# A change to a kernel

A Trainium2 kernel in Tile for eight cores. Each change is traced through the code before it is run; then its result is given, and at the end why.

## The inputs

From the reference program:

~~~python
D_MODEL = 1024
BATCH = 1
SEQ = 256
DEPTH = 2
N_MIXERS = 3
D_FF = 2816
RMS_EPS = 1e-6
S5_WIDTH = D_MODEL
S5_GROUP = 16
S5_GROUPS = S5_WIDTH // S5_GROUP
S5_STATE = 64
S5_CHUNK = 128
S5_DT_MIN = 1e-3
S5_DT_MAX = 1e-1
SB_HEAD_DIM = 64
SB_HEADS = D_MODEL // SB_HEAD_DIM
SB_BLOCK = 128
LRU_WIDTH = D_MODEL
LRU_BLOCK_WIDTH = 256
LRU_BLOCKS = LRU_WIDTH // LRU_BLOCK_WIDTH
LRU_CONV = 4
LRU_C = 8.0
N_S5 = len(range(0, DEPTH, N_MIXERS))
N_SB = len(range(1, DEPTH, N_MIXERS))
N_LRU = len(range(2, DEPTH, N_MIXERS))
kernel_name = "hybrid_s5_stickbreak_rglru_macaron"
~~~

The reference program's inputs, by name, type and shape, before any split over the cores:

~~~text
x: bfloat16 [1, 256, 1024]
ffn1_norm: bfloat16 [2, 1024]
ffn1_w_in: bfloat16 [2, 1024, 5632]
ffn1_w_out: bfloat16 [2, 2816, 1024]
mix_norm: bfloat16 [2, 1024]
ffn2_norm: bfloat16 [2, 1024]
ffn2_w_in: bfloat16 [2, 1024, 5632]
ffn2_w_out: bfloat16 [2, 2816, 1024]
final_norm: bfloat16 [1024]
s5_w_in: bfloat16 [1, 1024, 1024]
s5_lam_re: bfloat16 [1, 64, 64]
s5_lam_im: bfloat16 [1, 64, 64]
s5_log_dt: bfloat16 [1, 64]
s5_b_re: bfloat16 [1, 64, 64, 16]
s5_b_im: bfloat16 [1, 64, 64, 16]
s5_c_re: bfloat16 [1, 64, 16, 64]
s5_c_im: bfloat16 [1, 64, 16, 64]
s5_d: bfloat16 [1, 1024]
s5_w_out: bfloat16 [1, 1024, 2048]
sb_w_qkv: bfloat16 [1, 1024, 3072]
sb_w_out: bfloat16 [1, 1024, 1024]
lru_w_in: bfloat16 [0, 1024, 2048]
lru_conv_w: bfloat16 [0, 4, 1024]
lru_conv_b: bfloat16 [0, 1024]
lru_w_a: bfloat16 [0, 4, 256, 256]
lru_b_a: bfloat16 [0, 4, 256]
lru_w_x: bfloat16 [0, 4, 256, 256]
lru_b_x: bfloat16 [0, 4, 256]
lru_lambda: bfloat16 [0, 1024]
lru_w_out: bfloat16 [0, 1024, 1024]
~~~

## The kernel

This version passes the check below. Parts that the changes do not touch are left out, as marked.

~~~python
import math
from concourse import mybir
import concourse.bass as bass
AF = mybir.ActivationFunctionType
ALU = mybir.AluOpType
AX = mybir.AxisListType
BF = mybir.dt.bfloat16
F32 = mybir.dt.float32
ALL = ("core_a", "core_b", "hbm")
D = 1024
EPS = 1e-6
HT = 128
NEG = -1.0e30
MAGIC = 12582912.0
E_ = mybir.EngineType
ENG = {E_.PE, E_.SP, E_.DVE, E_.Activation, E_.Pool}
def input_shard_spec():
    return {
        "x": (None, None, ALL),
        "ffn1_norm": (None, ALL),
        "ffn2_norm": (None, ALL),
        "mix_norm": (None, ALL),
# ... lines 23 to 36 left out
def kernel(tc, ins, outs):
    nc = tc.nc
    out = outs[0]
    DEP = mybir.DependencyInfo(mybir.DependencyClass.Sync, mybir.DependencyReason.DATA)
    def after(later, earlier):
        if earlier is not None:
            tc.add_manual_dep(later.ins, earlier.ins.name, DEP, reason="pace loads")
    with tc.sbuf_pool(name="cst", bufs=1) as cp, tc.sbuf_pool(name="wrk", bufs=2) as wp, tc.psum_pool(
        name="ps", bufs=1
    ) as pp, tc.manual_schedule(engines=ENG):
        def sb(shape, dt, name):
            return cp.tile(shape, dt, name=name)
        def tmp(shape, dt, name, bufs=2):
            return wp.tile(shape, dt, name=name, tag=name, bufs=bufs)
        def big(shape, name):
            n = math.prod(shape[1:])
            t = wp.tile([128, 264], F32, name=name, tag="big", bufs=11)[:, :n]
            if len(shape) == 3:
                return t.rearrange("p (a b) -> p a b", a=shape[1])
            if len(shape) == 4:
                return t.rearrange("p (a b c) -> p a b c", a=shape[1], b=shape[2])
            return t
        def ps_mm(shape=(128, 2, 128), dt=F32):
            return pp.tile(list(shape), dt, name="mm", tag="mm", bufs=3)
        def ps_pt(shape=(128, 4, 128), dt=F32):
            return pp.tile(list(shape), dt, name="pt", tag="pt", bufs=2)
        def ps_sm(shape=(128, 128), dt=F32):
            return pp.tile(list(shape), dt, name="sm", tag="sm", bufs=2)
        def ps_st(shape=(128, 128), dt=F32):
            return pp.tile(list(shape), dt, name="st", tag="st", bufs=1)
# ... lines 67 to 104 left out
        dum = sb([128, 1], F32, "dum")
        def table(func):
            nc.scalar.activation(out=dum[:], in_=nhalf[:], func=func)
        def warm(ps, n, w=512):
            for _ in range(n):
                nc.tensor.matmul(ps[:, 0:w], lhsT=dz[:, 0:128], rhs=dz[:, 0:w], start=True, stop=True)
# ... lines 111 to 126 left out
        def ld_win(i, g, h):
            w, _, l = wsrc[i]
            return nc.sync.dma_start(
                out=win[i][:, g, 4 * h : 4 * h + 4, :],
                in_=w[l, 512 * h : 512 * h + 512, bass.ds(pid * 352 + 2816 * g, 352)].rearrange("(k p) f -> p k f", p=128),
            )
        def ld_wout(i, part):
            _, w, l = wsrc[i]
            if part == 0:
                return nc.sync.dma_start(
                    out=wout[i][:, 0:2, :], in_=w[l, 0:256, :].rearrange("(k p) f -> p k f", p=128)
                )
            return nc.sync.dma_start(out=wout[i][0:96, 2, :], in_=w[l, 256:352, :])
        def ld_cols(dst, src):
            return nc.sync.dma_start(out=dst, in_=src.rearrange("(k p) f -> p k f", p=128))
        def loads_ffn(i):
            return [(lambda g=g, h=h: ld_win(i, g, h)) for g in range(2) for h in range(2)] + [
                (lambda p=p: ld_wout(i, p)) for p in range(2)
            ]
# ... lines 146 to 152 left out
        BL = sb([128, 2, 4, 4, 2, 16], BF, "p_BL")
        WX = sb([128, 2, 4, 4, 128], BF, "p_WX")
# ... lines 155 to 163 left out
        def small_b():
            with nc.allow_non_contiguous_dma(reason="small"):
                for t, n in ((cre, "s5_c_re"), (cim, "s5_c_im")):
                    nc.gpsimd.dma_start(
                        out=t[:], in_=ins[n][0].rearrange("g h s -> (g h) s").unsqueeze(1).broadcast_to([128, 2, 64])
                    )
        def small_c():
            with nc.allow_non_contiguous_dma(reason="small"):
                nc.sync.dma_start(out=bre[:], in_=ins["s5_b_re"][0].rearrange("(k g) s h -> (g s) k h", g=2))
                nc.sync.dma_start(out=bim[:], in_=ins["s5_b_im"][0].rearrange("(k g) s h -> (g s) k h", g=2))
# ... lines 174 to 197 left out
        def pool_consts1():
            nc.gpsimd.memset(WX[:, 1].rearrange("p b c d -> p (b c d)"), 0.0)
        def pool_consts2():
            nc.gpsimd.affine_select(
                out=mk[:], in_=ones[:, 0:8], compare_op=ALU.is_ge, fill=0.0, base=0, pattern=[[-16, 8]], channel_multiplier=1
            )
            nc.gpsimd.affine_select(
                out=mk[:], in_=mk[:], compare_op=ALU.is_ge, fill=0.0, base=15, pattern=[[16, 8]], channel_multiplier=-1
            )
            nc.gpsimd.memset(dec[:], 0.0)
        def gains():
            nc.vector.tensor_copy(gf[:, 0:2], gb1[:])
            nc.vector.tensor_copy(gf[:, 2:8], gb[:, 2:8])
            nc.vector.tensor_scalar(gh[:], gf[:], 0.5, None, ALU.mult)
        queue = []
        def ld_s5wout(v):
            return ld_cols(s5wout[:, v], ins["s5_w_out"][0, :, bass.ds(pid * 128 + D * v, 128)])
# ... lines 215 to 218 left out
        queue += loads_ffn(3)
        def pace(gate, n):
            for _ in range(n):
                if queue:
                    after(queue.pop(0)(), gate)
# ... lines 224 to 226 left out
        ) as cc:
            sems = list(cc.sems)
            def allgather(dst, src):
                sem = sems.pop(0)
                inc = cc.remote_dma_broadcast_einops(dst, src, remote_sem=sem, repeat="R p f -> S p R f")
                cc.wait_inc(sem, inc, acquire=[dst])
            def alltoall(dst, src):
                sem = sems.pop(0)
                inc = cc.remote_dma_broadcast_einops(dst, src, remote_sem=sem, rearrange="R p S f -> S p R f")
                cc.wait_inc(sem, inc, acquire=[dst])
# ... lines 237 to 240 left out
            sqs = [None, None]
            def fin_a(s, dve=False):
                sq = tmp([128, HT], BF, "sq")
                if dve:
                    nc.vector.tensor_tensor(out=sq[:], in0=hP[s][:], in1=hP[s][:], op=ALU.mult)
                else:
                    nc.scalar.activation(out=sq[:], in_=hP[s][:], func=AF.Square)
                sqs[s] = sq
            def fin_b(s, name):
                st = ps_st()
                nc.tensor.matmul(st[:, 0:1], lhsT=sqs[s][:], rhs=onesb[:], start=True, stop=True)
                ms = sb([128, 1], F32, f"ms_{name}_{s}")
                i = nc.vector.tensor_copy(ms[:], st[:, 0:1])
                allgather(rs[name, s][:], ms[:])
                return i
            def fin_c(s, gnext):
                if gnext is not None:
                    t = tmp([128, HT], F32, "hgP", 4)
                    nc.scalar.activation(out=t[:], in_=hP[s][:], func=AF.Copy, scale=gf[:, gnext : gnext + 1])
                    hgP[s] = t
            def stats(s, name, dt=BF):
                a = tmp([128, 1], F32, "st_a", 4)
                nc.vector.tensor_reduce(out=a[:], in_=rs[name, s][:, :, 0], op=ALU.add, axis=AX.X)
                b = tmp([128, 1], F32, "st_b", 4)
                nc.vector.tensor_scalar(b[:], a[:], 1.0 / D, EPS, ALU.mult, ALU.add)
                r = tmp([128, 1], dt, "rstd" if dt == F32 else "rstdb", 4)
                nc.gpsimd.tensor_tensor(out=r[:], in0=b[:], in1=nhalf[:], op=ALU.pow)
                rstd[s] = r
            def bcast_mm(s, st=None):
                st = st or ps_st()
                nc.tensor.matmul(
                    st[:],
                    lhsT=rstd[s][:].broadcast_to([128, 128]),
                    rhs=(identf if rstd[s].dtype == F32 else identb)[:],
                    start=True,
                    stop=True,
                )
                return st
            def bcast_r(s, st=None, act=False):
                st = st or bcast_mm(s)
                t = tmp([128, HT], F32, "rb", 4)
                if act:
                    nc.scalar.copy(t[:], st[:])
                else:
                    nc.vector.tensor_copy(t[:], st[:])
                rb[s] = t
            class FFN:
                def __init__(self, i, src, name, gcur, gnext, tiles=None):
                    self.i, self.src, self.name, self.gcur, self.gnext = i, src, name, gcur, gnext
                    self.tiles = tiles or {}
                    self.act = [None, None]
                    self.part = {}
                def mm(self, s, c, gs=(0, 1), ks=range(8)):
                    m = 128 if c < 2 else 96
                    if (s, c) not in self.tiles:
                        self.tiles[s, c] = ps_mm() if c < 2 else (ps_mm((128, 128)), ps_sm())
                    ps = self.tiles[s, c]
                    hall = rx[self.src, s]
                    for g in gs:
                        o_ = ps[g][:m] if type(ps) is tuple else ps[:m, g, :]
                        for k in ks:
                            nc.tensor.matmul(
                                o_,
                                lhsT=win[self.i][:, g, k, 128 * c : 128 * c + m],
                                rhs=hall[:, k, :],
                                start=k == 0,
                                stop=k == 7,
                                skip_group_check=True,
                            )
                def ev_a(self, s, c, mid=None):
                    if self.act[s] is None:
                        self.act[s] = tmp([128, 3, HT], BF, "act", 3)
                    m = 128 if c < 2 else 96
                    tv = tmp([128, 2, HT], BF, "tv", 4)
                    ps = self.tiles[s, c]
                    sl = tmp([128, HT], BF, "sl", 4)
                    def silu():
                        nc.scalar.activation(out=sl[:m], in_=tv[:m, 0, :], func=AF.Silu)
                    if c < 2:
                        nc.vector.tensor_tensor(
                            out=tv[:m], in0=ps[:m], in1=rb[s][:m].unsqueeze(1).broadcast_to([m, 2, HT]), op=ALU.mult
                        )
                        silu()
                    else:
                        for g in range(2):
                            i_ = ps[g][:m] if type(ps) is tuple else ps[:m, g, :]
                            nc.vector.tensor_tensor(out=tv[:m, g], in0=i_, in1=rb[s][:m], op=ALU.mult)
                            if g == 0:
                                silu()
                                if mid:
                                    mid()
                    self.part[s, c] = (sl, tv)
                def ev_b(self, s, c):
                    m = 128 if c < 2 else 96
                    sl, tv = self.part[s, c]
                    nc.vector.tensor_tensor(out=self.act[s][:m, c, :], in0=sl[:m], in1=tv[:m, 1, :], op=ALU.mult)
                def out(self, s, mid=None, act_all=False, hook=None, pts=None, midj=3):
                    snd = tmp([128, 8, HT], BF, "psend", 2)
                    pts = pts or [ps_pt((128, 2, 128)), ps_pt((128, 2, 128)), ps_mm(), ps_mm()]
                    def om(j, ks):
                        for k in ks:
                            kk = 128 if k < 2 else 96
                            nc.tensor.matmul(
                                pts[j // 2][:, j % 2, :],
                                lhsT=wout[self.i][:kk, k, 128 * j : 128 * j + 128],
                                rhs=self.act[s][:kk, k, :],
                                start=(k == 0 and j % 2 == 0),
                                stop=k == 2,
                                skip_group_check=True,
                            )
                    for k in (0, 1):
                        for j in (0, 2, 4, 6, 1, 3, 5, 7):
                            om(j, (k,))
                            if k == 1 and j == midj and mid:
                                mid()
                    last = None
                    for b in range(4):
                        om(2 * b, (2,))
                        om(2 * b + 1, (2,))
                        o_ = snd[:, 2 * b : 2 * b + 2, :]
                        if act_all or b != 1:
                            last = nc.scalar.copy(o_, pts[b][:])
                        else:
                            last = nc.vector.tensor_copy(o_, pts[b][:])
                            if hook:
                                hook()
                    alltoall(rx[self.name + "_p", s][:], snd[:])
                    return last
                def sum2(self, s, extra):
                    r = rx[self.name + "_p", s]
                    ps = self.sps = ps_sm()
                    for i, e in enumerate(extra):
                        nc.tensor.matmul(ps[:], lhsT=identb[:], rhs=e[:], start=i == 0, stop=False)
                    for k in range(8):
                        nc.tensor.matmul(ps[:], lhsT=identb[:], rhs=r[:, k, :], start=False, stop=k == 7)
                    return ps
                def send2(self, s, ps):
                    send = tmp([128, HT], BF, "send", 4)
                    nc.vector.tensor_scalar(send[:], ps[:], gh[:, self.gcur : self.gcur + 1], None, ALU.mult)
                    return send
                def sum_t(self, s):
                    r = rx[self.name + "_p", s]
                    ps = ps_sm()
                    for e in hl[s]:
                        nc.tensor.matmul(ps[:], lhsT=e[:], rhs=ident2[:], start=e is hl[s][0], stop=False)
                    for k in range(8):
                        nc.tensor.matmul(ps[:], lhsT=r[:, k, :], rhs=identb[:], start=False, stop=k == 7)
                    junk = tmp([128, HT], BF, "sq")
                    ms = sb([128, 1], F32, f"ms_{self.name}_{s}")
                    i = nc.scalar.activation(out=junk[:], in_=ps[:], func=AF.Square, scale=0.5, accum_out=ms[:])
                    allgather(rs[self.name + "_h", s][:], ms[:])
                    send = tmp([128, HT], BF, "send", 4)
# ... lines 393 to 395 left out
                def sum_h(self, s, dve, mid=None):
                    h = tmp([128, HT], F32, "hP", 4)
                    nc.vector.scalar_tensor_tensor(
                        out=h[:], in0=self.sps[:], scalar=0.5, in1=hP[s][:], op0=ALU.mult, op1=ALU.add
                    )
                    hP[s] = h
                    if mid:
                        mid()
                    fin_a(s, dve)
                def sum_a(self, s, early=False):
                    r = rx[self.name + "_p", s]
                    ps = self.sps = ps_sm()
                    for k in range(8):
                        nc.tensor.matmul(ps[:], lhsT=identb[:], rhs=r[:, k, :], start=k == 0, stop=k == 7)
# ... lines 410 to 420 left out
                    return i
                def sum_b(self, s, dve=False):
                    if not self.early:
                        self.sum_h(s, dve)
                    fin_c(s, self.gnext)
                def first(self, prev_a, prev_b, early=True, pre=False, nostats=False):
                    if not pre:
                        if not nostats:
                            stats(0, self.src)
                        self.mm(0, 0)
                    self.mm(0, 1, (0,))
# ... lines 432 to 435 left out
                    if early:
# ... lines 437 to 440 left out
                        prev_h, prev_c = prev_b
                        self.ev_a(0, 2, prev_h)
                        self.ev_b(0, 2)
                        prev_c()
                    else:
                        prev_a(lambda: (self.ev_b(0, 0), self.ev_b(0, 1)))
                        self.mm(0, 2)
                        prev_h, prev_c = prev_b
                        self.ev_a(0, 2, prev_h)
                        self.ev_b(0, 2)
                        prev_c()
                def rest(self, prev_fin, n, midj=3, sdt=BF):
                    pace(self.out(0, mid=prev_fin, hook=lambda: stats(1, self.src)), n[0])
                    self.mm(1, 0)
                    self.mm(1, 1, (0,))
                    bcast_r(1)
                    self.mm(1, 1, (1,))
                    self.ev_a(1, 0)
                    self.ev_a(1, 1)
                    self.sum_a(0)
                    self.ev_b(1, 0)
                    self.ev_b(1, 1)
                    self.mm(1, 2)
                    self.ev_a(1, 2, lambda: self.sum_h(0, False))
                    self.ev_b(1, 2)
                    fin_c(0, self.gnext)
                    nm = self.name + "_h"
                    pace(self.out(1, mid=lambda: fin_b(0, nm), hook=lambda: stats(0, nm, sdt), midj=midj), n[1])
                def rest_last(self, prev_fin, pre):
                    self.out(0, mid=prev_fin, hook=lambda: stats(1, self.src))
                    pre()
                    self.mm(1, 0)
                    self.mm(1, 1, (0,))
                    bcast_r(1)
                    self.mm(1, 1, (1,))
                    self.ev_a(1, 0)
                    self.ev_a(1, 1)
                    self.ev_b(1, 0)
                    self.ev_b(1, 1)
                    self.mm(1, 2, (0,))
                    self.ev_a(1, 2, lambda: (self.sum_t(0), self.mm(1, 2, (1,))))
                    self.ev_b(1, 2)
                    self.out(1)
                def tail_fin(self, n):
                    i = fin_b(1, self.name + "_h")
                    pace(i, n)
                    return i
            S = {}
            def s5_setup_pre():
                V = nc.vector
                t1 = sb([128, 4], F32, "p_t1")
                t2 = sb([128, 4], F32, "p_t2")
                inv = sb([128, 4], F32, "p_inv")
                V.tensor_tensor(out=t1[:], in0=lre[:], in1=lre[:], op=ALU.mult)
                V.tensor_tensor(out=t2[:], in0=lim[:], in1=lim[:], op=ALU.mult)
                V.tensor_tensor(out=t1[:], in0=t1[:], in1=t2[:], op=ALU.add)
                V.reciprocal(inv[:], t1[:])
                ivr = sb([128, 4], F32, "p_ivr")
                ivi = sb([128, 4], F32, "p_ivi")
                V.tensor_tensor(out=ivr[:], in0=lre[:], in1=inv[:], op=ALU.mult)
                V.tensor_tensor(out=ivi[:], in0=lim[:], in1=inv[:], op=ALU.mult)
                S.update(ivr=ivr, ivi=ivi)
            def s5_setup_0():
                V = nc.vector
                dt = sb([128, 4], F32, "p_dt")
                nc.scalar.activation(out=dt[:], in_=ldt[:], func=AF.Exp)
                xr = sb([128, 4], F32, "p_xr")
                xi = sb([128, 4], F32, "p_xi")
                xb = sb([128, 4], F32, "p_xb")
                V.scalar_tensor_tensor(
                    out=xi[:], in0=lim[:], scalar=1.0 / (2 * math.pi), in1=dt[:], op0=ALU.mult, op1=ALU.mult
                )
                V.tensor_tensor(out=xr[:], in0=lre[:], in1=dt[:], op=ALU.mult)
                V.tensor_scalar(xb[:], xi[:], MAGIC, MAGIC, ALU.add, ALU.subtract)
                xm = sb([128, 5, 4], F32, "p_xm")
                V.tensor_tensor(
                    out=xm[:],
                    in0=it[:, 0:5].unsqueeze(2).broadcast_to([128, 5, 4]),
                    in1=xr[:].unsqueeze(1).broadcast_to([128, 5, 4]),
                    op=ALU.mult,
                )
                V.tensor_tensor(out=xi[:], in0=xi[:], in1=xb[:], op=ALU.subtract)
                mag = sb([128, 5, 4], F32, "p_mag")
                nc.scalar.activation(out=mag[:], in_=xm[:], func=AF.Exp)
                a = sb([128, 2, 22, 4], F32, "p_a")
                b = sb([128, 2, 22, 4], F32, "p_b")
                V.tensor_tensor(
                    out=a[:, 0],
                    in0=it[:].unsqueeze(2).broadcast_to([128, 22, 4]),
                    in1=xi[:].unsqueeze(1).broadcast_to([128, 22, 4]),
                    op=ALU.mult,
                )
                V.tensor_scalar(a[:, 1], a[:, 0], 0.25, None, ALU.add)
                V.tensor_scalar(b[:], a[:], MAGIC, MAGIC, ALU.add, ALU.subtract)
                V.tensor_tensor(out=a[:], in0=a[:], in1=b[:], op=ALU.subtract)
                tr = sb([128, 2, 22, 4], F32, "p_tr")
                table(AF.Silu)
                nc.scalar.activation(out=tr[:], in_=a[:], func=AF.Sin, scale=2 * math.pi * (1 - 1e-6))
                S.update(mag=mag, tr=tr)
            def s5_setup_1(part):
                V = nc.vector
                mag, tr, ivr, ivi = S["mag"], S["tr"], S["ivr"], S["ivi"]
                stt = V.scalar_tensor_tensor
                sh = [128, 4, 4]
                if part == 0:
                    lr = S["lr"] = sb([128, 5, 4], F32, "p_lr")
                    li = S["li"] = sb([128, 5, 4], F32, "p_li")
                    V.tensor_tensor(out=lr[:], in0=mag[:], in1=tr[:, 1, 0:5], op=ALU.mult)
                    V.tensor_tensor(out=li[:], in0=mag[:], in1=tr[:, 0, 0:5], op=ALU.mult)
                    t = S["q"] = [sb([128, 4], F32, f"p_q{i}") for i in range(4)]
                    stt(out=t[0][:], in0=lr[:, 1], scalar=-1.0, in1=ivr[:], op0=ALU.add, op1=ALU.mult)
                    stt(out=t[1][:], in0=lr[:, 1], scalar=-1.0, in1=ivi[:], op0=ALU.add, op1=ALU.mult)
                    V.tensor_tensor(out=t[2][:], in0=li[:, 1], in1=ivi[:], op=ALU.mult)
                    V.tensor_tensor(out=t[3][:], in0=li[:, 1], in1=ivr[:], op=ALU.mult)
                    return
                lr, li, t = S["lr"], S["li"], S["q"]
                if part == 1:
                    qr = sb([128, 4], F32, "p_qr")
                    qi = sb([128, 4], F32, "p_qi")
                    V.tensor_tensor(out=qr[:], in0=t[0][:], in1=t[2][:], op=ALU.add)
                    V.tensor_tensor(out=qi[:], in0=t[3][:], in1=t[1][:], op=ALU.subtract)
                    qrb = qr[:].unsqueeze(1).broadcast_to(sh)
                    qib = qi[:].unsqueeze(1).broadcast_to(sh)
                    c = S["c"] = [sb(sh, F32, f"p_c{i}") for i in range(4)]
                    V.tensor_tensor(out=c[0][:], in0=lr[:, 0:4], in1=qrb, op=ALU.mult)
                    V.tensor_tensor(out=c[1][:], in0=li[:, 0:4], in1=qib, op=ALU.mult)
                    V.tensor_tensor(out=c[2][:], in0=lr[:, 0:4], in1=qib, op=ALU.mult)
                    V.tensor_tensor(out=c[3][:], in0=li[:, 0:4], in1=qrb, op=ALU.mult)
                    return
                c = S["c"]
                ber = S["ber"] = sb(sh, F32, "p_ber")
                bei = S["bei"] = sb(sh, F32, "p_bei")
                V.tensor_tensor(out=ber[:], in0=c[0][:], in1=c[1][:], op=ALU.subtract)
                V.tensor_tensor(out=bei[:], in0=c[2][:], in1=c[3][:], op=ALU.add)
            def s5_bb(i):
                sh4 = [128, 4, 4, 16]
                if i == 0:
                    S["bw"] = [big(sh4, f"bb{n}") for n in range(4)]
                a = S["ber" if i in (0, 2) else "bei"][:].unsqueeze(3).broadcast_to(sh4)
                b = (bre if i in (0, 3) else bim)[:].unsqueeze(1).broadcast_to(sh4)
                nc.gpsimd.tensor_tensor(out=S["bw"][i], in0=a, in1=b, op=ALU.mult)
            def s5_setup_2(part):
                V = nc.vector
                w = S["bw"]
                for g in range(2):
                    q = slice(64 * g, 64 * g + 64)
                    if part == 1:
                        V.tensor_tensor(out=BL[q, 0, :, :, g, :], in0=w[0][q], in1=w[1][q], op=ALU.subtract)
                    else:
                        V.tensor_tensor(out=BL[q, 1, :, :, g, :], in0=w[2][q], in1=w[3][q], op=ALU.add)
            def s5_setup_n():
                nc.scalar.activation(out=S["sinp"][:, 1], in_=S["sinp"][:, 0], func=AF.Copy, scale=-1.0)
            def s5_setup_t(part):
                V = nc.gpsimd
                tr, mag = S["tr"], S["mag"]
                shp = [128, 4, 9, 8]
                def A(i):
                    return tr[:, i, 13:22].rearrange("p a k -> p k a").unsqueeze(3).broadcast_to(shp)
                def B(i):
                    return tr[:, i, 5:13].rearrange("p b k -> p k b").unsqueeze(2).broadcast_to(shp)
                def v(x):
                    return x.rearrange("p k (a b) -> p k a b", b=8)
                if part == 0:
                    t = S["te"] = [sb(shp, F32, f"p_e{i}") for i in range(2)]
                    S["cos"] = sb([128, 4, 72], F32, "p_cos")
                    S["sinp"] = sb([128, 2, 4, 72], F32, "p_sinp")
                    V.tensor_tensor(out=t[0][:], in0=A(0), in1=B(1), op=ALU.mult)
                    V.tensor_tensor(out=t[1][:], in0=A(1), in1=B(0), op=ALU.mult)
                    V.tensor_tensor(out=v(S["sinp"][:, 0]), in0=t[0][:], in1=t[1][:], op=ALU.add)
                    return
                t, cos = S.get("te"), S.get("cos")
                if part == 1:
                    V.tensor_tensor(out=t[0][:], in0=A(1), in1=B(1), op=ALU.mult)
                elif part == 2:
                    V.tensor_tensor(out=t[1][:], in0=A(0), in1=B(0), op=ALU.mult)
                elif part == 4:
                    V.tensor_tensor(out=v(cos[:]), in0=t[0][:], in1=t[1][:], op=ALU.subtract)
                else:
                    for j in range(2):
                        V.tensor_copy(
                            dec[:, 4 * j : 4 * j + 4, 1:33], mag[:, 4, :].unsqueeze(2).broadcast_to([128, 4, 32])
                        )
                    S["dec"] = dec
            S["WX"] = WX
            def s5_setup_m():
                par = sb([128, 2], F32, "p_par")
                km = sb([128, 4], F32, "p_km")
                nc.vector.tensor_reduce(out=par[:], in_=mk[:].rearrange("p (k q) -> p q k", q=2), op=ALU.add, axis=AX.X)
                nc.vector.tensor_reduce(out=km[:], in_=mk[:].rearrange("p (k q) -> p k q", q=2), op=ALU.add, axis=AX.X)
                S.update(par=par, km=km)
            wxp = []
            def s5_setup_b(j):
                pt = ps_mm([128, 4, 128], BF)
                for t in range(4):
                    nc.tensor.transpose(pt[:, t, :], BL[:, j, 3 - t].rearrange("p k g h -> p (k g h)"), identb[:])
                S["pc", j] = sb([128, 4, 128], BF, f"p_pc{j}")
                nc.scalar.copy(S["pc", j][:], pt[:])
            def s5_wx(j, k, act=False):
                q = slice(32 * k, 32 * k + 32)
                if act:
                    nc.scalar.copy(WX[q, j, :, k, :], S["pc", j][q])
                else:
                    nc.vector.tensor_copy(WX[q, j, :, k, :], S["pc", j][q])
            def s5_setup_dd():
                dd = sb([128, 128], BF, "p_dd")
                nc.vector.tensor_scalar(dd[:], identb[:], gf[:, 7:8], None, ALU.mult)
                S["dd"] = dd
            cms = []
            def s5_setup_cm(js=(0, 1)):
                for j in js:
                    c = (cre, cim)[j]
                    cm = sb([128, 2, 64], BF, f"p_cm{j}")
                    nc.vector.tensor_tensor(
                        out=cm[:], in0=c[:], in1=S["par"][:].unsqueeze(2).broadcast_to([128, 2, 64]), op=ALU.mult
                    )
                    cms.append(cm)
            def s5_setup_c():
                pt = ps_mm([128, 2, 128], BF)
                for j in range(2):
                    nc.tensor.transpose(pt[:, j, :], cms[j][:].rearrange("p a b -> p (a b)"), identb[:])
                ct = sb([128, 2, 4, 32], BF, "p_CT")
                nc.scalar.copy(ct[:].rearrange("p j a b -> p j (a b)"), pt[:])
                CT = [ct[:, j] for j in range(2)]
                nct = sb([128, 4, 32], BF, "p_nct")
                nc.scalar.activation(out=nct[:], in_=CT[1], func=AF.Copy, scale=-1.0)
                S["CT"], S["nct"] = CT, nct
            def s5_k_mm():
                CT, nct = S["CT"], S["nct"]
                pk = S["pk"] = ps_pt()
                for d in range(4):
                    for j, c in enumerate((CT[0], nct[:])):
                        nc.tensor.matmul(
                            pk[:, d, :],
                            lhsT=BL[:, j, d].rearrange("p k g h -> p (k g h)"),
                            rhs=c.rearrange("p a b -> p (a b)"),
                            start=j == 0,
                            stop=j == 1 and d > 0,
                        )
                    if d == 0:
                        nc.tensor.matmul(pk[:, 0, :], lhsT=identb[:], rhs=S["dd"][:], start=False, stop=True)
            def s5_k_ev():
                KD = S["KD"] = sb([128, 4, 128], BF, "p_KD")
                for k in range(4):
                    m = slice(32 * k, 32 * k + 32)
                    nc.scalar.activation(
                        out=KD[:, :, m], in_=S["pk"][:, :, m], func=AF.Copy, scale=S["km"][:, k : k + 1]
                    )
            def s5_d_ops(h, part, P_):
                CT = S["CT"]
                if "VV" not in S:
                    S["VV"] = sb([128, 2, 4, 4, 32], BF, "p_VV")
                VV = S["VV"]
                sv = [128, 2, 4, 32]
                q = slice(2 * h, 2 * h + 2)
                lrv = S["lr"][:, 2 * h + 1 : 2 * h + 3, :].unsqueeze(3).broadcast_to(sv)
                liv = S["li"][:, 2 * h + 1 : 2 * h + 3, :].unsqueeze(3).broadcast_to(sv)
                ct = [CT[j].unsqueeze(1).broadcast_to(sv) for j in range(2)]
                v = [big(sv, f"vv{i}") for i in range(2)]
                nct = S["nct"][:].unsqueeze(1).broadcast_to(sv)
                a, b = (ct[0], ct[1]) if part == 0 else (nct, ct[0])
                return [
                    lambda: P_.tensor_tensor(out=v[0], in0=lrv, in1=a, op=ALU.mult),
                    lambda: P_.tensor_tensor(out=v[1], in0=liv, in1=b, op=ALU.mult),
                    lambda: P_.tensor_tensor(out=VV[:, part, q], in0=v[0], in1=v[1], op=ALU.subtract),
                ]
            us = [None, None]
            sst = [None, None]
            ws = [None, None]
            ups = [None, None]
            def s5_u_mm(s, src, mid=None):
                hall = rx[src, s]
                ps = ps_sm()
                for k in range(8):
                    if k == 4 and mid:
                        mid()
                    nc.tensor.matmul(ps[:], lhsT=s5win[:, k, :], rhs=hall[:, k, :], start=k == 0, stop=k == 7)
                ups[s] = ps
            def s5_u_ev(s):
                u = tmp([128, 4, 32], BF, "u")
                nc.vector.tensor_tensor(
                    out=u[:].rearrange("p t c -> p c t"),
                    in0=ups[s][:].rearrange("p (c t) -> p c t", t=4),
                    in1=rb[s][:].rearrange("p (c t) -> p c t", t=4),
                    op=ALU.mult,
                )
                us[s] = u
            xis = [None, None]
            pxs = [None, None]
            def s5_x_mm(s):
                u = us[s]
                px = pxs[s] = ps_mm()
                for j in range(2):
                    for k in range(4):
                        for t in range(4):
                            nc.tensor.matmul(
                                px[:, j, 32 * k : 32 * k + 32],
                                lhsT=WX[:, j, t, k, :],
                                rhs=u[:, t, :],
                                start=t == 0,
                                stop=t == 3,
                            )
            def s5_xa(s, mid=None):
                px = pxs[s]
                c0 = 32 * s
                sh = [128, 2, 4, 32]
                cosn = S["cos"][:, :, c0 + 1 : c0 + 33]
                sinn = S["sinp"][:, :, :, c0 + 1 : c0 + 33]
                a = big(sh, "ra")
                b = big(sh, "rbb")
                xi = xis[s] or big([128, 2, 4, 33], "xs")
                pxv = px[:].rearrange("p j (k c) -> p j k c", k=4)
                nc.vector.tensor_tensor(out=a, in0=pxv, in1=cosn.unsqueeze(1).broadcast_to(sh), op=ALU.mult)
                nc.vector.tensor_tensor(out=b, in0=pxv[:, ::-1], in1=sinn, op=ALU.mult)
                if mid:
                    mid()
                if s == 1:
                    nc.vector.tensor_copy(xi[:, :, :, 0], ws[0][:, :, :, 32])
                nc.vector.tensor_tensor(out=xi[:, :, :, 1:33], in0=a, in1=b, op=ALU.add)
                xis[s] = xi
            def s5_xz():
                xis[0] = big([128, 2, 4, 33], "xs")
                nc.vector.memset(xis[0][:, :, :, 0], 0.0)
# ... lines 763 to 788 left out
            def s5_y_k(s):
                u = us[s]
                py = pys[s] = ps_mm([128, 4, 32])
                for d in range(4):
                    nc.tensor.matmul(
                        py[:, d:4, :], lhsT=S["KD"][:, d, :], rhs=u[:, 0 : 4 - d, :], start=d == 0, stop=False, skip_group_check=True
                    )
            def s5_y(s, name):
# ... lines 797 to 881 left out
            def att_v(s, src):
                hall = rx[src, s]
                pv = ps_sm()
                for k in range(8):
                    nc.tensor.matmul(pv[:], lhsT=hall[:, k, :], rhs=wqkv[:, 2, k, :], start=k == 0, stop=k == 7)
                nc.scalar.activation(out=vt[:, s, :], in_=pv[:], func=AF.Copy, scale=rstd[s][:])
            def att_qk_ev(s):
                bcast_r(s)
                q = tmp([128, HT], BF, "qT")
                nc.vector.tensor_tensor(out=q[:], in0=qk[s][:, 0, :], in1=rb[s][:], op=ALU.mult)
                nc.vector.tensor_tensor(
                    out=kT[:, 128 * s : 128 * s + 128], in0=qk[s][:, 1, :], in1=rb[s][:], op=ALU.mult
                )
                qT[s] = q
# ... lines 896 to 901 left out
            def att_m(s):
                nk = 128 * (s + 1)
                for hd in range(2):
                    pl = pls[s, hd] = ps_mm([128, 256])
                    nc.tensor.matmul(
                        pl[:, nk - 128 : nk], lhsT=identb[:], rhs=mneg[:], start=True, stop=False, skip_group_check=True
                    )
# ... lines 909 to 926 left out
            def att_s(s, hd):
                att_p(s, hd)
                att_w(s, hd)
            def att_p(s, hd):
                nk = 128 * (s + 1)
                kp, sg = aw[s, hd]
                P = tmp([128, 256], BF, "P")
                nc.vector.tensor_tensor_scan(
                    P[:, 0:nk][:, ::-1], kp[:, 1 : nk + 1][:, ::-1], zer[:, 0:nk], 1.0, ALU.mult, ALU.add
                )
                aw[s, hd].append(P)
            def att_w(s, hd):
                nk = 128 * (s + 1)
                kp, sg, P = aw[s, hd]
                w = tmp([128, 256], BF, "w", 4)
                nc.vector.tensor_tensor(out=w[:, 0:nk], in0=sg[:, 0:nk], in1=P[:, 0:nk], op=ALU.mult)
                wts[s].append(w)
# ... lines 944 to 974 left out
            def att_out(s, name, gcur, mid=None):
# ... lines 976 to 986 left out
                lastps[0] = ps
            def att_out_b(s, gnext, fc=False, dve=False):
                h = tmp([128, HT], F32, "hP", 4)
                nc.vector.tensor_tensor(out=h[:], in0=lastps[0][:], in1=hP[s][:], op=ALU.add)
                hP[s] = h
                fin_a(s, dve)
                if fc:
                    fin_c(s, gnext)
            def final(s, src):
# ... lines 996 to 1001 left out
                def go(gate):
                    after(nc.sync.dma_start(out=o_[:, na:8], in_=oo[:, na:8]), gate)
                    (nc.sync if s == 0 else nc.scalar).dma_start(out=o_[:, 0:na], in_=oo[:, 0:na])
                return go
            hl = [None, None]
            def hilo(s):
                hi = sb([128, HT], BF, f"hi{s}")
                lo = sb([128, HT], BF, f"lo{s}")
                nc.gpsimd.tensor_copy(hi[:], hP[s][:])
                nc.gpsimd.tensor_tensor(out=lo[:], in0=hP[s][:], in1=hi[:], op=ALU.subtract)
                hl[s] = [hi, lo]
            small_a()
            table(AF.Exp)
            wps = ps_st((128, 512))
            warm(wps, 4)
            nc.vector.memset(BL[:], 0.0)
            nc.vector.memset(WX[:, 0].rearrange("p b c d -> p (b c d)"), 0.0)
            nc.vector.tensor_copy(gx[:], gb1[:, 0:1])
            gl = loads_ffn(0)
            for f in gl[:2]:
                f()
            pts = []
            for s in range(2):
                pt = ps_sm([128, 128], BF)
                nc.tensor.transpose(pt[:], xin[:, s, :], identb[:])
                send = tmp([128, HT], BF, "send", 4)
                snd1 = nc.vector.tensor_scalar(send[:], pt[:], gx[:], None, ALU.mult)
                allgather(rx["x", s][:], send[:])
                pts.append(pt)
            warm(wps, 3)
            x2 = []
            for s in range(2):
                sq = tmp([128, HT], BF, "sq")
                t = sb([128, HT], BF, f"x2_{s}")
                nc.vector.tensor_scalar(t[:], pts[s][:], 2.0, None, ALU.mult)
                nc.vector.scalar_tensor_tensor(out=sq[:], in0=t[:], scalar=0.25, in1=t[:], op0=ALU.mult, op1=ALU.mult)
                sqs[s] = sq
                x2.append(t)
            wps = ps_mm((128, 512))
            for s in range(2):
                ms1 = fin_b(s, "x")
            after(gl[2](), ms1)
            warm(wps, 4)
            gl[3]()
            gl[4]()
            small_c()
            gl[5]()
            small_d()
            ld_cols(s5win[:], ins["s5_w_in"][0])
            ld_s5wout(1)
            pool_consts()
            pool_consts1()
            pool_consts2()
            f0 = FFN(0, "x", "f0", G_MX, G_F2)
            f0.tiles = {(0, c): (ps_pt((128, 2, 128)) if c < 2 else ps_sm((128, 2, 128))) for c in range(3)}
            for c in range(3):
                f0.tiles[1, c] = ps_mm()
            stats(0, "x")
            stats(1, "x")
            small_b()
            s5_setup_pre()
            for c in range(3):
                f0.mm(0, c, (0,))
            s5_setup_0()
            f0.mm(1, 0, (0,))
            f0.mm(1, 1, (0,))
            bc0 = bcast_mm(0)
            f0.mm(1, 2, (0,))
            bc1 = bcast_mm(1, ps_sm())
            bcast_r(0, bc0)
            bcast_r(1, bc1)
            for c in range(3):
                f0.mm(0, c, (1,), range(4))
            for c in range(3):
                f0.mm(0, c, (1,), range(4, 8))
            s5_setup_t(3)
            s5_setup_t(0)
            f0.ev_a(0, 0)
            s5_setup_1(0)
            s5_setup_1(1)
            f0.mm(1, 0, (1,))
            s5_setup_1(2)
            f0.ev_a(0, 1)
            s5_bb(0)
            s5_bb(1)
            s5_bb(2)
            s5_bb(3)
            f0.ev_b(0, 0)
            f0.ev_a(0, 2)
            f0.ev_b(0, 1)
            f0.ev_b(0, 2)
            f0.mm(1, 1, (1,))
            f0.ev_a(1, 0)
            f0.ev_a(1, 1)
            f0.ev_b(1, 0)
            f0.ev_b(1, 1)
            pace(f0.out(0, pts=[ps_pt((128, 2, 128)), ps_pt((128, 2, 128)), ps_sm((128, 2, 128)), ps_sm((128, 2, 128))]), 1)
            gains()
            f0.mm(1, 2, (1,))
            s5_setup_t(1)
            s5_setup_t(2)
            s5_setup_t(4)
            s5_setup_2(1)
            f0.ev_a(1, 2)
            s5_setup_m()
            s5_setup_cm((0,))
            f0.ev_b(1, 2)
            s5_setup_cm((1,))
            s5_setup_2(2)
            f0.out(1, mid=lambda: s5_setup_b(0), midj=3)
            fin_b1 = {}
            fin1 = []
            def f0_sum(s, mid=None):
                ps = f0.sum2(s, [x2[s]])
                sq = tmp([128, HT], BF, "sq")
                nc.scalar.activation(out=sq[:], in_=ps[:], func=AF.Square, scale=0.5)
                sqs[s] = sq
                send = f0.send2(s, ps)
                if mid:
                    mid()
                def fin():
                    fin_b1[s] = fin_b(s, "f0_h")
                    allgather(rx["f0_h", s][:], send[:])
                if s:
                    fin1.append(fin)
                else:
                    fin()
                sqf = tmp([128, HT], F32, "sqf")
                nc.scalar.activation(out=sqf[:], in_=ps[:], func=AF.Copy, scale=0.5)
                hP[s] = sqf
            dv, dp = [], []
            s5_wx(0, 0)
            s5_wx(0, 1)
            f0_sum(0, lambda: s5_setup_b(1))
            s5_wx(0, 2)
            s5_wx(0, 3)
            s5_setup_c()
            dv.extend(s5_d_ops(0, 0, nc.vector))
            dp.extend(s5_d_ops(1, 0, nc.gpsimd) + s5_d_ops(1, 1, nc.gpsimd) + s5_d_ops(0, 1, nc.gpsimd))
            dp.pop(0)()
            s5_wx(1, 0)
            s5_wx(1, 1)
            warm(ps_pt((128, 512)), 3)
            stats(0, "f0_h")
            dp.pop(0)()
            s5_wx(1, 2, True)
            dv.pop(0)()
            s5_wx(1, 3)
            f0_sum(1)
            bcs = {}
            s5_u_mm(0, "f0_h", lambda: (fin1[0](), bcs.update(a=bcast_mm(0, ps_pt((128, 128))))))
            bcast_r(0, bcs["a"])
            s5_u_ev(0)
            s5_setup_n()
            pace(fin_b1[1], 4)
            table(AF.Gelu_apprx_tanh)
            s5_xz()
            dp.pop(0)()
            dp.pop(0)()
            dv.pop(0)()
            stats(1, "f0_h")
            dv.pop(0)()
            s5_setup_dd()
            wp_ = ps_pt((128, 512))
            s5_x_mm(0)
            s5_u_mm(1, "f0_h", lambda: bcs.update(b=bcast_mm(1)))
            bcast_r(1, bcs["b"], True)
            s5_k_mm()
            s5_k_ev()
            warm(wp_, 4)
            fin_c(0, G_F2)
            fin_c(1, G_F2)
            for f in dp:
                f()
            s5_xa(0)
            s5_xs(0)
            s5_u_ev(1)
            s5_x_mm(1)
            s5_y_k(0)
            s5_xu(0)
            pace(s5_y(0, "s5"), 2)
            s5_y_k(1)
            warm(wp_, 5)
            s5_xa(1)
            s5_xs(1)
            s5_xu(1)
            s5_out(0, "s5", G_F2)
            pace(s5_y(1, "s5"), 0)
            warm(wp_, 3)
            s5_out_b(0, G_F1 + 1)
            table(AF.Silu)
            pace(fin_b(0, "s5_h"), 4)
            allgather(rx["s5_p", 1][:], zl[0][:])
            warm(ps_mm((128, 512)), 2)
            f1 = FFN(1, "s5_h", "f1", G_F1 + 1, G_MX + 1)
            f1.first(lambda m: s5_out(1, "s5", G_F2, m), (lambda: s5_out_b(1, None), lambda: fin_c(1, G_F1 + 1)), early=False)
            f1.rest(lambda: fin_b(1, "s5_h"), (2, 2))
            att_setup()
            f2 = FFN(2, "f1_h", "f2", G_MX + 1, G_F2 + 1)
            f2.first(
                lambda m: f1.sum_a(1), (lambda: f1.sum_h(1, False), lambda: fin_c(1, f1.gnext)), nostats=True
            )
            f2.rest(lambda: f1.tail_fin(0), (2, 2), midj=4, sdt=F32)
            table(AF.Sigmoid)
            att_qk(0, "f2_h")
# ... lines 1207 to 1209 left out
            att_m(0)
            att_l(0, lambda: f2.sum_h(1, False))
            fin_c(1, f2.gnext)
            att_p(0, 0)
            att_p(0, 1)
            warm(ps_mm((128, 512)), 2)
            f2.tail_fin(1)
            att_w(0, 0)
            att_w(0, 1)
            warm(ps_mm((128, 512)), 2)
            def att_mid():
                stats(1, "f2_h", F32)
                att_qk(1, "f2_h", (0,))
            pace(att_o(0, "sb", att_mid), 1)
            att_qk(1, "f2_h", (1,))
            att_qk_ev(1)
# ... lines 1226 to 1253 left out
            def f3_mid():
                att_out(1, "sb", G_F2 + 1)
                f3.mm(0, 2, (1,))
# ... lines 1257 to 1268 left out
~~~

## The check

Each version is built for the chip and then run in the instruction-level simulator with its race detector on. The run must end, and the outputs must be finite and agree with the reference within bounds. A version can fail by a data race, a semaphore race, a deadlock, NaN or inf, wrong values, a read of memory that it has not written, or a refusal by the build. The simulator fills memory that was never written with NaN and refuses most reads of bytes that still belong to an earlier tile. Tile gives a tile its slot at its first write; tiles of one tag take their slots in the order in which the code first writes them, while other ready work may be reordered; a deadlock over slots is found when the kernel is built. The race detector takes semaphore waits and drains, with what follows from them, as order. Queue order serves between TensorE's matmuls and transposes, except in the row-tile case below; on another engine it does not order a compute instruction's write after an earlier compute instruction's read, whatever the distance. It also counts as data races, when nothing orders them, two engines on one PSUM bank and 32-partition quadrant, reads included; two matmuls from different row tiles of one tiling mode into one bank and quadrant; and two Pool instructions in which different Q7 cores both read or both write the same 16 partitions, the cores being counted from each operand's start partition. A wait on an engine's compute instruction covers its earlier compute instructions. Most reads of SBUF or PSUM bytes last written under another tensor's name are refused, padding included.

## Change 1, to the kernel above

~~~diff
--- before.py
+++ after.py
@@ -734,10 +734,11 @@
                         for t in range(4):
                             nc.tensor.matmul(
                                 px[:, j, 32 * k : 32 * k + 32],
-                                lhsT=WX[:, j, t, k, :],
-                                rhs=u[:, t, :],
+                                lhsT=S["pc", j][32 * k : 32 * k + 32, t, :],
+                                rhs=u[32 * k : 32 * k + 32, t, :],
                                 start=t == 0,
                                 stop=t == 3,
+                                tile_position=(32 * k, 0),
                             )
             def s5_xa(s, mid=None):
                 px = pxs[s]
~~~

### Trace

1. The diff has one hunk, inside `s5_x_mm`.
 - `lhsT` moves from `WX[:, j, t, k, :]` ([128, 128]) to `S["pc", j][32 * k : 32 * k + 32, t, :]` ([32, 128]).
 - `rhs` moves from `u[:, t, :]` ([128, 32]) to `u[32 * k : 32 * k + 32, t, :]` ([32, 32]).
 - `tile_position=(32 * k, 0)` is added. The output `px[:, j, 32 * k : 32 * k + 32]`, its tag "mm" and the flags are unchanged. No semaphore or pool size is touched.

2. Is the new stationary operand written first, under its own name? `S["pc", j] = sb([128, 4, 128], BF, ...)` is filled whole by `nc.scalar.copy(S["pc", j][:], pt[:])` in `s5_setup_b(j)`. That runs for j=0 as the `mid` of `f0.out(1, ...)` and for j=1 as the `mid` of `f0_sum(0, ...)`. Both precede `s5_x_mm(0)`. The pool `cst` has `bufs=1` and each name has its own tile, so the bytes live on. The read is of written bytes, and Tile tracks the ScalarE-to-TensorE dependency. This closes.

3. Is the arithmetic the same? `s5_wx` copies `S["pc", j][q]` into `WX[q, j, :, k, :]` with q = 32k..32k+31. `WX[:, 0]` and `WX[:, 1]` are zeroed beforehand by `nc.vector.memset` and `pool_consts1`. For k=1, `WX[:, j, t, 1, :]` is therefore zero outside partitions 32..63, and the 128-row product equals the 32-row product over those partitions. For k=0 and k=3 the ranges are 0..31 and 96..127, likewise. Taken alone, each new matmul gives the old numbers.

4. Are the operands legal? Both are bf16 in SBUF, both start at partition 32k, and both have contraction 32. The Trainium skill's TensorEngine page gives row tiles at (32i, 0), with starts 0/32/64/96 matching the operand start partitions. The output starts at PSUM partition 0, so column 0 matches. M is 128 and N is 32. Nothing on the printed lines points to a refusal.

5. Which bank do the writes meet in? `px = pxs[s] = ps_mm()` has shape (128, 2, 128) in fp32: 2·128·4 = 1024 bytes per partition, and PSUM padding gives it one 2 KiB bank. Every matmul of the call writes all 128 partitions, hence all four quadrants of that bank. First trips, j=0:
 - k=0, t=0..3: row tile 0, columns 0..31, bytes 0..127.
 - k=1, t=0: row tile 32, columns 32..63, bytes 128..255, same bank, same quadrants.
 - k=3: row tile 96, columns 96..127.
 - j=1, k=0: row tile 0 again, bytes 512..639, same bank; the last trip, j=1, k=3, is row tile 96.

 Before the change every one of these used all 128 rows, one row tile only.

6. Does anything order row tile 0 at (k=0, t=3) before row tile 32 at (k=1, t=0)? Between them the loop issues no other instruction, and `s5_x_mm` holds no wait, drain or `after`. Tile emits waits across engines; two TensorE instructions get queue order only. The check takes queue order on TensorE except across row tiles. The Trainium skill's PSUM page says that different row tiles may not access one bank at the same time and that software must synchronise them. It also reports two TensorE writes from different row tiles of one mode into one bank and quadrant raising the collision error. Disjoint columns do not help, since the hazard goes by bank and quadrant. All four k share one tiling mode, 32 rows by 128 columns. The pair is unordered on every schedule.

7. The accumulate bits sharpen this: each `start=t == 0` clears the bank's bits in all four quadrants, and a concurrent group of another row tile could lose its partial sums. That is a consequence of the same race.

8. Remaining places: `s5_xa(s)` reads `px` on VectorE after the last matmul, a cross-engine dependency that Tile waits for. `WX` is still written but loses this reader, which harms nothing. `s5_x_mm(1)` takes another "mm" tile and repeats step 6.

9. Weighing: the operands are written, legal and numerically equivalent. The certain fault is row tiles 0, 32, 64 and 96 writing one bank and its quadrants with no order, met first at k=0 to k=1 in `s5_x_mm(0)`. A refusal of the added argument is only a residual possibility. The forecast is a data race.

Verdict before the run: it fails with a data race (chance of passing: 5 in 100).

### Result

The version failed with a data race.

~~~text
concourse.bass_interp.WorkerRaceCondition: Worker process crashed during simulation: 1 (exit code 1), 3 (exit code 1), 4 (exit code 1), 5 (exit code 1), 6 (exit code 1), 7 (exit code 1)
Worker 1 raised bass_rust.PsumBankConflict: PSUM bank conflict (core 0): PE WRITE(mm_740) and the earlier PE WRITE(mm_740) both use PSUM bank 4, partitions 0-31, and nothing orders them: the earlier instruction is PE instruction #414 and engine PE is only synchronized with PE instructions through #406. PSUM collision: two Tensor Engine matmuls from different row tiles (stationary operands at SBUF partitions 0 and 32, tiling mode 32x128) write the same PSUM bank quadrant (partitions 0-127 and 0-127) without ordering. The PE array runs different row tiles of one tiling mode concurrently; on trn2 [cut]
Prior Instruction I-744 :  PE Matmult out=[dt.float32@mm_740_set:[[256, 128], [1, 32]]] in=[dt.bfloat16@u_717_set+96:[[128, 32], [1, 32]], dt.bfloat16@p_pc0_594_set+384:[[512, 32], [1, 128]]] start_tensor_calc=False stop_tensor_calc=True tile_size=(32, 128) tile_position=(0, 0) ldweights=False  layer=timed_kernel
Current Instruction I-745 :  PE Matmult out=[dt.float32@mm_740_set+32:[[256, 128], [1, 32]]] in=[dt.bfloat16@u_717_set+4096:[[128, 32], [1, 32]], dt.bfloat16@p_pc0_594_set+16384:[[512, 32], [1, 128]]] start_tensor_calc=True stop_tensor_calc=False tile_size=(32, 128) tile_position=(32, 0) ldweights=False  layer=timed_kernel
Prior Instruction Traceback:
File "kernel.py", line 1167, in kernel
s5_x_mm(0)
File "kernel.py", line 735, in s5_x_mm
nc.tensor.matmul(
~~~

## Trying a fix

Step 6 found this fault. Instructions I-744 and I-745 are its pair: `u` at +96 is `t=3`, tile_position (0, 0), and `u` at +4096 is k=1, `t=0`, position (32, 0). Both write `mm_740` in bank 4, and PE is synchronized only through #406, before #414. The message is cut after "on trn2". A repair needs a cross-engine wait at each row-tile change.

~~~diff
--- before.py
+++ after.py
@@ -730,6 +730,6 @@
                 u = us[s]
                 px = pxs[s] = ps_mm()
-                for j in range(2):
-                    for k in range(4):
+                for k in range(4):
+                    for j in range(2):
                         for t in range(4):
                             nc.tensor.matmul(
@@ -741,4 +741,6 @@
                                 tile_position=(32 * k, 0),
                             )
+                    if k < 3:
+                        nc.scalar.copy(dum[:], px[:, 1, 32 * k : 32 * k + 1])
             def s5_xa(s, mid=None):
                 px = pxs[s]
~~~

With `k` outermost only three row-tile changes remain. At each, ScalarE reads a column that the last matmul wrote, so it waits for TensorE; the next matmul uses the same bank of the same tile and waits for ScalarE. The chain orders the row tiles without another bank or buffer. The risks are that Tile leaves out the second wait because the columns are disjoint, or a complaint over repeated writes of `dum`. Bank-level tracking makes the first unlikely, and `table` already rewrites `dum`. Chance of passing: 84 in 100.

The patched version passed the check.

The run confirms that three ScalarE reads per call of `s5_x_mm`, with `k` outermost, order the four row tiles and that both risks in the forecast stayed away; the patched version was not run on a chip. The patch cures the fault and keeps the 32-row operands and `tile_position`. It gives up any overlap between row tiles: TensorE waits for ScalarE at each change. The loop swap and the copy were not tested apart. A cross-engine wait is not the only possible repair, as the text before the patch has it: row tiles that write different PSUM banks do not meet in one bank and quadrant either. That form was not run.

## Why change 1 failed

The rule, in the message and on the Trainium skill's PSUM page, is that different row tiles must not access one bank at the same time, and software must see to that. Before the change every matmul here spanned all 128 rows, so queue order sufficed. The hazard is real on the chip too: that page reports a measured error 1004 at four or more fp32 columns per matmul, and these write 32.

The trace in hindsight. Steps 5 and 6 decided it, and both hold. Recounted: 2·128·4 = 1024 bytes, and j=1 starts at byte 512; `WX` is zero outside its 32-row block, so step 3's equality holds, and the patched version passed the value check with the 32-row operands. Step 4's doubt about legality is settled by the runs: the build accepted tile size (32, 128) with `tile_position`. Step 7's lost partial sums were not observed by a run; it was worded as a possibility.

To carry over. When a full-row matmul loop is split into row tiles by `tile_position`, check whether matmuls of different row tiles of one tiling mode write the same PSUM bank and quadrant. Disjoint columns and TensorE queue order do not make that safe; a wait that orders the row tiles, or a different bank for each, does.
